# A change to a kernel

A Trainium2 kernel in Tile for eight cores. Each change is traced through the code before it is run; then its result is given, and at the end why.

## The inputs

From the reference program:

~~~python
D_MODEL = 2048
BATCH = 1
SEQ = 256
DEPTH = 1
CHUNK = 64
EPS = 1e-6
M_WIDTH = D_MODEL // 2
M_HEADS = 4
M_HEAD_DIM = M_WIDTH // M_HEADS
CONV_WIDTH = 4
S_WIDTH = D_MODEL // 4
S_GROUP = 16
S_GROUPS = S_WIDTH // S_GROUP
S_STATE = 64
STEP_MIN = 1e-3
STEP_MAX = 1e-1
N_BRANCH = 2
IN_COLS = 2 * M_WIDTH + S_WIDTH + N_BRANCH * D_MODEL
FFN_HIDDEN = ((-(-8 * D_MODEL // 3) + 255) // 256) * 256
kernel_name = 'hybrid_mlstm_s5_gated_block'
_first_inputs = setup_float32
_narrow_inputs = setup_float32
~~~

The reference program's inputs, by name, type and shape, before any split over the cores:

~~~text
x: bfloat16 [1, 256, 2048]
norm_mix_g: bfloat16 [1, 2048]
w_in: bfloat16 [1, 2048, 6656]
conv_w: bfloat16 [1, 4, 1024]
conv_b: bfloat16 [1, 1024]
w_q: bfloat16 [1, 4, 256, 256]
w_k: bfloat16 [1, 4, 256, 256]
w_v: bfloat16 [1, 4, 256, 256]
w_if: bfloat16 [1, 3072, 8]
b_if: bfloat16 [1, 8]
mh_norm_g: bfloat16 [1, 1024]
skip: bfloat16 [1, 1024]
w_up_m: bfloat16 [1, 1024, 2048]
s5_a_re: bfloat16 [1, 32, 64]
s5_a_im: bfloat16 [1, 32, 64]
s5_log_step: bfloat16 [1, 32]
s5_b_re: bfloat16 [1, 32, 64, 16]
s5_b_im: bfloat16 [1, 32, 64, 16]
s5_c_re: bfloat16 [1, 32, 16, 64]
s5_c_im: bfloat16 [1, 32, 16, 64]
s5_d: bfloat16 [1, 512]
w_glu: bfloat16 [1, 512, 512]
b_glu: bfloat16 [1, 512]
w_up_s: bfloat16 [1, 512, 2048]
b_gate: bfloat16 [1, 4096]
w_out: bfloat16 [1, 2048, 2048]
norm_ffn_g: bfloat16 [1, 2048]
w_ffn_gate: bfloat16 [1, 2048, 5632]
w_ffn_up: bfloat16 [1, 2048, 5632]
w_ffn_down: bfloat16 [1, 5632, 2048]
norm_final_g: bfloat16 [2048]
~~~

## The kernel

This version passes the check below. Parts that the changes do not touch are left out, as marked.

~~~python
import math
import numpy as np
import ml_dtypes
import concourse.bass as bass
from concourse import mybir
BF = mybir.dt.bfloat16
F32 = mybir.dt.float32
AF = mybir.ActivationFunctionType
OP = mybir.AluOpType
ALL8 = ("core_a", "core_b", "hbm")
HEAD = ("core_a", "core_b")
EPS = 1e-6
MAGIC = 12582912.0
def input_shard_spec():
    return {
        "conv_w": (None, None, HEAD),
        "conv_b": (None, HEAD),
        "w_q": (None, HEAD, None, None),
        "w_k": (None, HEAD, None, None),
        "w_v": (None, HEAD, None, None),
        "mh_norm_g": (None, ALL8),
        "skip": (None, ALL8),
# ... lines 23 to 38 left out
def _consts():
# ... lines 40 to 53 left out
        for tt in range(2):
            selres[pp, tt, r % 2, tt * 64 + 4 * q + r // 2] = 1
    selg = np.zeros((128, 128))
    for fc in range(4):
        selg[fc, fc::4] = 1
    mask0 = np.where(p[:, None] <= np.arange(256)[None, :], 1.0, 0.0)
    mask1 = np.where(p[:, None] <= np.arange(128)[None, :], 1.0, 0.0)
    cb = np.concatenate([ident, -ident, ones, maskc.reshape(128, 256), mask0, mask1,
                         wide, selres.reshape(128, 512), selg], axis=1)
    iota = np.broadcast_to(np.arange(256, dtype=np.float64), (128, 256))
    sel2 = (p[:, None] // 4 == p[None, :] // 4).astype(np.float64)
    cf = np.concatenate([iota, sel2], axis=1)
    pc = np.zeros((8, 128, 258))
    for c in range(8):
        h = c // 2
        for r in range(8):
            pc[c, r * 8 + h, 0:128] = 1
            pc[c, r * 8 + 4 + h, 128:256] = 1
        pc[c, :, 256 + c % 2] = 0.5
    return cb.astype(ml_dtypes.bfloat16), cf.astype(np.float32), pc.astype(np.float32)
def kernel(tc, ins, outs):
    nc = tc.nc
    out = outs[0]
    V, S, G, T, SP = nc.vector, nc.scalar, nc.gpsimd, nc.tensor, nc.sync
    ncb, ncf, npc = _consts()
    dcb = nc.inline_tensor(ncb, name="cb_tab")
    dcf = nc.inline_tensor(ncf, name="cf_tab")
    dpc = nc.inline_tensor(npc, name="pc_tab")
    pid = SP.partition_id()
    par = pid % 2
    hd = pid // 2
    pair = (V.partition_id() // 2) * 2
    SYNC = mybir.DependencyInfo(mybir.DependencyClass.Sync, mybir.DependencyReason.DATA)
    with (
        tc.sbuf_pool(name="sb", bufs=1) as pool,
        tc.sbuf_pool(name="ra", bufs=1) as pra,
        tc.sbuf_pool(name="rb", bufs=1) as prb_,
        tc.sbuf_pool(name="rc", bufs=1) as prc,
        tc.sbuf_pool(name="tmp", bufs=2) as tmp,
        tc.psum_pool(name="ps", bufs=8) as psp,
    ):
        places = {
            "xs": (pra, 0), "wx": (pra, 8), "xT": (pra, 16), "wg0": (pra, 24), "wg1": (pra, 32), "wop": (pra, 40), "wu": (pra, 44),
            "bu": (pra, 0), "y1": (pra, 2), "y2": (pra, 4), "zz": (pra, 6),
            "lf": (pra, 8), "Fc": (pra, 9), "av": (pra, 10), "Mx": (pra, 11), "e2": (pra, 12), "zt": (pra, 13), "om": (pra, 14), "skx": (pra, 15),
            "wfd0": (pra, 0), "wfd1": (pra, 4), "wfd2": (pra, 8), "wfd3": (pra, 12), "wfd4": (pra, 16), "wfd5": (pra, 20),
            "wf1": (pra, 24),
            "jk0": (prb_, 12), "jk1": (prb_, 14), "jk2": (prb_, 16), "jk3": (prb_, 18), "jk4": (prb_, 4), "jk5": (prb_, 6),
            "wglu": (prb_, 0), "wum": (prb_, 8), "wout": (prb_, 12),
            "hT": (prb_, 12), "db0": (prb_, 0), "db1": (prb_, 2), "db2": (prb_, 4), "db3": (prb_, 6), "gf": (prb_, 8), "jkf": (prb_, 10),
            "ph": (prc, 0), "gt0": (prc, 0), "gt1": (prc, 2), "scm": (prb_, 4), "qa": (prb_, 6), "rd": (prc, 2),
        }
        def sb(shape, dt, name):
            if name in places:
                p, o = places[name]
                return p.tile(shape, dt, name=name, tag=name, offset=o * 1024)
            return pool.tile(shape, dt, name=name)
        def tp(shape, dt, tag):
            return tmp.tile(shape, dt, name=tag, tag=tag)
        cnt = [0]
        def ps(shape, dt=F32):
            cnt[0] += 1
            return psp.tile(shape, dt, name="ps%d" % cnt[0], tag="b")
        def ld(out, in_, eng=None, after=None):
            d = (eng or SP).dma_start(out=out, in_=in_)
            if after is not None:
                tc.add_manual_dep(d.ins, after.ins.name, SYNC, reason="order of loads")
            return d
        with tc.manual_schedule():
            rG = sb([64, 256], F32, "rG")
            rS = sb([64, 8, 256], BF, "rS")
            rM = sb([128, 8, 256], BF, "rM")
            rMg = [sb([128, 8, 256], BF, "rMg%d" % j) for j in range(2)]
# ... lines 127 to 129 left out
            rD = [sb([128, 2, 512], BF, "rD%d" % j) for j in range(4)]
            rO = sb([128, 8, 512], BF, "rO")
            xs = sb([128, 2, 2048], BF, "xs")
            xv = ins["x"][0].rearrange("(tt p) d -> p tt d", p=128)
            cb = sb([128, 1920], BF, "cb")
            cf = sb([128, 384], F32, "cf")
            pc = sb([128, 258], F32, "pc")
            gmix = sb([128, 16], BF, "gmix")
            prA = sb([10, 128], BF, "prA")
# ... lines 139 to 145 left out
            W = ins["w_in"][0].rearrange("(p k) c -> p k c", k=16)
            wx = sb([128, 16, 128], BF, "wx")
            wu = sb([128, 16, 64], BF, "wu")
            wop = sb([128, 16, 128], BF, "wop")
            wg = [sb([128, 16, 256], BF, "wg%d" % b) for b in range(2)]
            xT = sb([128, 16, 256], BF, "xT")
            for tt in range(2):
# ... lines 153 to 182 left out
            WIF = ins["w_if"][0]
# ... lines 184 to 194 left out
            ld(s5d[:], ins["s5_d"][0].rearrange("(p o) -> p o", o=1))
            ld(pc[:], dpc[bass.ds(pid, 1), :, :].rearrange("o p f -> (o p) f"))
            ld(wop[:], W[:, :, bass.ds(1024 + pid * 128, 128)])
            def load_gate(b, i, after=None):
                return ld(wg[b][:, 8 * i:8 * i + 8, :], W[:, 8 * i:8 * i + 8, bass.ds(2560 + b * 2048 + pid * 256, 256)], after=after)
            load_gate(1, 0)
            wglu = sb([128, 4, 512], BF, "wglu")
# ... lines 202 to 215 left out
            cc_cm = tc.collective(replica_groups=[list(range(8))],
                                  shared_outs=[t[:] for t in (rG, rS, rM, *rMg, *rX, rQ, rR, *rD, rO)], sems=17)
            with cc_cm as cc:
                sems = iter(cc.sems)
                def exch(dst, src, dst_tile, **kw):
                    sem = next(sems)
                    inc = cc.remote_dma_broadcast_einops(dst, src, remote_sem=sem, **kw)
                    cc.wait_inc(sem, inc, acquire=[dst_tile[:]])
                epst = sb([128, 1], F32, "epst")
                hpi = sb([128, 1], F32, "hpi")
                zero = sb([128, 1], F32, "zero")
                onec = sb([128, 1], F32, "onec")
                lne = sb([128, 1], F32, "lne")
                ones8 = sb([8, 128], F32, "ones8")
                wz = sb([128, 512], BF, "wz")
                xm = sb([128, 2, 260], BF, "xm")
                V.memset(wz[:], 0.0)
                for t, v in ((epst, EPS), (hpi, math.pi / 2), (zero, 0.0), (onec, 1.0), (lne, math.log(EPS)), (ones8, 1.0)):
                    V.memset(t[:], v)
                V.memset(xm[:, :, 0:4], 0.0)
                def warm(n):
                    pw_ = ps([128, 512])
                    for _ in range(n):
                        T.matmul(pw_[:, 0:256], lhsT=wz[:, 0:128], rhs=wz[:, 0:256], start=True, stop=True)
                warm(22)
                pcA = sb([128, 14], F32, "pcA")
                pcAb = sb([128, 8], BF, "pcAb")
# ... lines 243 to 263 left out
                def sumsq(eng, tt, slot, o, n):
                    jk = sb([128, 1024], BF, "jk%d" % jkn[0])
                    jkn[0] += 1
                    xa = xs[:, tt, o:o + n]
                    if eng is S:
                        S.activation(jk[:, 0:n], xa, AF.Square, accum_out=ss[:, tt, slot:slot + 1])
                    else:
                        V.scalar_tensor_tensor(out=jk[:, 0:n], in0=xa, scalar=1.0, in1=xa, op0=OP.mult, op1=OP.mult, accum_out=ss[:, tt, slot:slot + 1])
                def radd(tt):
                    V.tensor_reduce(out=sst[:, tt:tt + 1], in_=ss[:, tt, :], axis=mybir.AxisListType.X, op=OP.add)
                def rnorm(tt):
                    S.activation(r1[:, tt:tt + 1], sst[:, tt:tt + 1], AF.Ln, scale=1.0 / 2048, bias=epst[:])
                    S.activation(r1[:, tt:tt + 1], r1[:, tt:tt + 1], AF.Exp, scale=-0.5)
                def mkdg(tt):
                    V.tensor_scalar(out=dg[:, tt, :], in0=ident, scalar1=r1[:, tt:tt + 1], scalar2=None, op0=OP.mult)
                xsv = xs[:].rearrange("p tt (q k) -> p tt k q", k=16)
                ptb = {}
                def xpose(tt, b):
                    pt = ps([128, 4, 128])
                    for kk in range(4):
                        T.matmul(pt[:, kk, :], lhsT=xsv[:, tt, 4 * b + kk, :], rhs=dg[:, tt, :], start=True, stop=True)
                    ptb[tt, b] = pt
                def evac_dve(tt, b):
                    V.tensor_tensor(out=xT[:, 4 * b:4 * b + 4, tt * 128:tt * 128 + 128], in0=ptb[tt, b][:],
                                    in1=gmf[:, 4 * b:4 * b + 4].unsqueeze(2).to_broadcast([128, 4, 128]), op=OP.mult)
                def evac_act(tt, b):
                    for kk in range(4):
                        k = 4 * b + kk
                        S.activation(xT[:, k, tt * 128:tt * 128 + 128], ptb[tt, b][:, kk, :], AF.Copy, scale=gmf[:, k:k + 1])
                sumsq(S, 0, 0, 0, 1024)
                sumsq(S, 0, 1, 1024, 512)
# ... lines 295 to 299 left out
                sumsq(S, 1, 1, 512, 1024)
                S.activation(step[:], ls[:], AF.Exp)
                sumsq(V, 1, 2, 1536, 512)
                for b in range(4):
# ... lines 304 to 339 left out
                V.reciprocal(l2[:], l2[:])
                def proj(dst, w, c0, cn, ks=range(16)):
                    for k in ks:
                        T.matmul(dst, lhsT=w[:, k, c0:c0 + cn], rhs=xT[:, k, :], start=(k == 0), stop=(k == 15))
# ... lines 344 to 353 left out
                S.activation(c1[:], rd[:, :, 1], AF.Sin, scale=-6.283185, bias=hpi[:])
                S.activation(sn[:], ph[:], AF.Sin, scale=6.283185)
                S.activation(cs[:], rd[:], AF.Sin, scale=-6.283185, bias=hpi[:])
                S.activation(uT[:], pu[:], AF.Copy)
                abr = sb([128, 2], F32, "abr")
# ... lines 359 to 364 left out
                V.tensor_tensor(out=abr[:], in0=mag[:], in1=c1[:], op=OP.mult)
                V.tensor_scalar(out=abr[:], in0=abr[:], scalar1=-1.0, scalar2=None, op0=OP.add)
                V.tensor_tensor(out=t1[:], in0=abi[:], in1=aim, op=OP.mult)
                V.tensor_tensor(out=cfi[:], in0=abi[:], in1=are, op=OP.mult)
                V.tensor_tensor(out=cfr[:], in0=abr[:], in1=are, op=OP.mult)
                V.tensor_tensor(out=t2[:], in0=abr[:], in1=aim, op=OP.mult)
                V.tensor_tensor(out=cfr[:], in0=cfr[:], in1=t1[:], op=OP.add)
                V.tensor_tensor(out=cfi[:], in0=cfi[:], in1=t2[:], op=OP.subtract)
                V.tensor_tensor(out=cfr[:], in0=cfr[:], in1=l2[:], op=OP.mult)
# ... lines 374 to 381 left out
                V.tensor_tensor(out=bb[:, :, 0, :], in0=bb[:, :, 0, :], in1=u1[:, :, 0, :], op=OP.subtract)
                V.tensor_tensor(out=bb[:, :, 1, :], in0=bb[:, :, 1, :], in1=u1[:, :, 1, :], op=OP.add)
                Z = sb([128, 2, 2, 64], BF, "Z")
                sC2 = sb([64, 2, 2, 64], BF, "sC2")
                G.tensor_copy(sC2[:], sC[:].unsqueeze(2).to_broadcast([64, 2, 2, 64]))
                for j in range(2):
                    V.tensor_tensor(out=Z[:, j, :, :].rearrange("p r (g c) -> p r g c", c=16),
                                    in0=bb[:, j, :, :].unsqueeze(2).to_broadcast([128, 2, 4, 16]),
                                    in1=maskc[:, 0, j, :].rearrange("p (g c) -> p g c", c=16).unsqueeze(1).to_broadcast([128, 2, 4, 16]),
                                    op=OP.mult)
                V.tensor_copy(xm[:, :, 4:260], rO[:, bass.ds(pair, 2), 0:256])
                xmt = xm[:, :, 4:260]
                xc = sb([128, 2, 256], BF, "xc")
                for c in range(2):
                    pv = ps([128, 256])
                    for jj in range(4):
                        T.matmul(pv[:], lhsT=diag[:, 2 * jj + c, :], rhs=xm[:, c, 1 + jj:257 + jj], start=(jj == 0), stop=(jj == 3))
                    S.activation(xc[:, c, :], pv[:], AF.Silu, bias=pcA[:, 8 + c:9 + c])
                BT = sb([64, 2, 2, 128], BF, "BT")
                pz = ps([64, 2, 2, 128], BF)
# ... lines 402 to 405 left out
                CT = sb([128, 3, 2, 64], BF, "CT")
# ... lines 407 to 412 left out
                T.transpose(pB[:], prB[:], ident[0:12, 0:12])
                pcB = sb([128, 12], F32, "pcB")
                pcH = sb([128, 12], F32, "pcH")
                V.tensor_copy(pcB[:], pB[:])
                V.tensor_scalar(out=pcH[:], in0=pcB[:], scalar1=0.5, scalar2=None, op0=OP.mult)
                wifs = sb([128, 4, 8], BF, "wifs")
                V.tensor_scalar(out=wifs[:], in0=wif[:, 0:4, :], scalar1=0.5, scalar2=None, op0=OP.mult)
                bif8 = sb([8, 1], F32, "bif8")
                V.tensor_scalar(out=bif8[:], in0=bifr[:], scalar1=0.125, scalar2=None, op0=OP.mult)
                sk = sb([128, 2], F32, "sk")
                skx = sb([128, 256], F32, "skx")
                qa = sb([128, 256], F32, "qa")
                V.tensor_scalar(out=sk[:], in0=pc[:, 256:258], scalar1=pcB[:, 1:2], scalar2=None, op0=OP.mult)
                V.tensor_scalar(out=skx[:], in0=xc[:, 0, :], scalar1=sk[:, 0:1], scalar2=None, op0=OP.mult)
                V.scalar_tensor_tensor(out=skx[:], in0=xc[:, 1, :], scalar=sk[:, 1:2], in1=skx[:], op0=OP.mult, op1=OP.add)
                qT = sb([128, 2, 256], BF, "qT")
                kT = sb([128, 2, 256], BF, "kT")
                pqk = []
                for w in (wq, wk):
                    pq = ps([128, 2, 256])
                    for e in range(2):
                        for c in range(2):
                            T.matmul(pq[:, e, :], lhsT=w[:, c, e * 128:e * 128 + 128], rhs=xc[:, c, :], start=(c == 0), stop=(c == 1))
                    pqk.append(pq)
                S.activation(qT[:], pqk[0][:], AF.Copy)
                V.tensor_scalar(out=kT[:], in0=pqk[1][:], scalar1=0.0625, scalar2=None, op0=OP.mult)
                vT = sb([128, 256], BF, "vT")
                pvt = ps([128, 256])
                for c in range(2):
                    T.matmul(pvt[:], lhsT=wv[:, c, 0:128], rhs=xmt[:, c, :], start=(c == 0), stop=(c == 1))
                S.activation(vT[:], pvt[:], AF.Copy)
                bu = sb([128, 2, 2, 256], BF, "bu")
                pbs = []
                for j in range(2):
                    pb = ps([128, 2, 256])
                    for ri in range(2):
# ... lines 449 to 454 left out
                gp = sb([8, 256], F32, "gp")
                i_gp = V.tensor_scalar(out=gp[:], in0=pg[:], scalar1=bif8[:], scalar2=None, op0=OP.add)
                exch(rG[:].rearrange_multi_partition("(r g) t -> r g t", g=8), gp[:], rG, repeat="R g t -> S R g t")
                load_gate(1, 1, after=i_gp)
                for i in range(2):
# ... lines 460 to 465 left out
                WO = ins["w_out"][0].rearrange("(r j p) c -> p r j c", j=2, p=128)
                ld(wout[:, :, 0, :], WO[:, :, 0, :])
                for j in range(2):
                    S.activation(bu[:, j, :, :], pbs[j][:], AF.Copy)
                zz = sb([128, 2, 2, 256], BF, "zz")
                y1 = sb([128, 2, 2, 256], BF, "y1")
                y2 = sb([128, 2, 2, 256], BF, "y2")
                csb = [cs[:, j, :].unsqueeze(1).to_broadcast([128, 2, 256]) for j in range(2)]
                snb = [sn[:, j, :].unsqueeze(1).to_broadcast([128, 2, 256]) for j in range(2)]
                po = ps([128, 256])
                proj(po[:], wop, 0, 128)
                to = sb([128, 256], F32, "to")
                S.activation(to[:], po[:], AF.Tanh, scale=0.5)
                S.preload_act_table_set("natural_log_exp_and_others")
                for j in range(2):
                    V.tensor_tensor(out=y1[:, j, :, :], in0=bu[:, j, :, :], in1=csb[j], op=OP.mult)
                    V.tensor_tensor(out=y2[:, j, :, :], in0=bu[:, j, :, :], in1=snb[j], op=OP.mult)
                pzr = [None, None]
                def zrot(j):
                    pr_ = ps([128, 2, 256])
                    T.matmul(pr_[:, 0, :], lhsT=ident, rhs=y1[:, j, 0, :], start=True, stop=False)
                    T.matmul(pr_[:, 0, :], lhsT=ident, rhs=y2[:, j, 1, :], start=False, stop=True)
                    T.matmul(pr_[:, 1, :], lhsT=ident, rhs=y1[:, j, 1, :], start=True, stop=False)
                    T.matmul(pr_[:, 1, :], lhsT=negI, rhs=y2[:, j, 0, :], start=False, stop=True)
                    pzr[j] = pr_
                zrot(0)
                zrot(1)
                pif = ps([128, 2, 256])
                for i in (1, 0):
                    T.matmul(pif[:, i, :], lhsT=pc[0:64, 128 * i:128 * i + 128], rhs=rG[:], start=True, stop=True)
                psc = ps([128, 384])
                for e in range(2):
                    T.matmul(psc[:, 0:256], lhsT=kT[:, e, 0:128], rhs=qT[:, e, :], start=(e == 0), stop=(e == 1))
                for e in range(2):
                    T.matmul(psc[:, 256:384], lhsT=kT[:, e, 128:256], rhs=qT[:, e, 128:256], start=(e == 0), stop=(e == 1))
                vs = sb([128, 2, 256], BF, "vs")
                pvs = ps([128, 2, 256])
                for t in range(2):
                    for c in range(2):
                        T.matmul(pvs[:, t, :], lhsT=xmt[:, c, t * 128:t * 128 + 128], rhs=wv[:, c, :], start=(c == 0), stop=(c == 1))
                def scan(j):
                    mb = mag[:, j:j + 1].to_broadcast([128, 256])
                    for ri in range(2):
                        V.tensor_tensor_scan(out=zz[:, j, ri, :], data0=mb, data1=pzr[j][:, ri, :], initial=0.0, op0=OP.mult, op1=OP.add)
                lf = sb([128, 256], F32, "lf")
                S.activation(lf[:], pif[:, 1, :], AF.Abs)
                S.activation(lf[:], lf[:], AF.Exp, scale=-1.0)
                S.activation(lf[:], lf[:], AF.Ln, bias=1.0)
                S.activation(vs[:], pvs[:], AF.Copy)
                scan(0)
                G.tensor_tensor(out=y1[:, 0, :, :], in0=zz[:, 0, :, :], in1=csb[0], op=OP.mult)
                G.tensor_tensor(out=y2[:, 0, :, :], in0=zz[:, 0, :, :], in1=snb[0], op=OP.mult)
                scan(1)
                V.tensor_tensor(out=y1[:, 1, :, :], in0=zz[:, 1, :, :], in1=csb[1], op=OP.mult)
                V.tensor_tensor(out=y2[:, 1, :, :], in0=zz[:, 1, :, :], in1=snb[1], op=OP.mult)
                pgt = [ps([128, 2, 256]) for _ in range(2)]
                proj(pgt[1][:, 0, :], wg[1], 0, 128)
                scm = sb([128, 384], F32, "scm")
                V.tensor_tensor(out=scm[:], in0=psc[:], in1=mask, op=OP.mult)
                V.scalar_tensor_tensor(out=lf[:], in0=pif[:, 1, :], scalar=0.0, in1=lf[:], op0=OP.min, op1=OP.subtract)
                Fc = sb([128, 256], F32, "Fc")
                V.tensor_tensor_scan(out=Fc[:], data0=onec[:].to_broadcast([128, 256]), data1=lf[:], initial=0.0, op0=OP.mult, op1=OP.add)
                av = sb([128, 256], F32, "av")
                V.tensor_tensor(out=av[:], in0=pif[:, 0, :], in1=Fc[:], op=OP.subtract)
                ac = sb([128, 2], F32, "ac")
                for t in range(2):
                    jk2 = tp([128, 128], F32, "jk2")
                    V.scalar_tensor_tensor(out=jk2[:], in0=av[:, t * 128:t * 128 + 128], scalar=1.0, in1=ident, op0=OP.mult, op1=OP.mult,
                                           accum_out=ac[:, t:t + 1])
                Mx = sb([128, 256], F32, "Mx")
                V.tensor_tensor_scan(out=Mx[:], data0=zero[:].to_broadcast([128, 256]), data1=av[:], initial=0.0, op0=OP.add, op1=OP.max)
                py = ps([64, 256])
                for j in range(2):
# ... lines 539 to 542 left out
                dd0 = sb([128, 384], F32, "dd0")
                S.activation(dd0[:, 0:256], Mx[:], AF.Exp, scale=-1.0, bias=ac[:, 0:1])
                S.activation(dd0[:, 256:384], Mx[:, 128:256], AF.Exp, scale=-1.0, bias=ac[:, 1:2])
                e2 = sb([128, 256], F32, "e2")
                G.tensor_tensor(out=e2[:], in0=Fc[:], in1=Mx[:], op=OP.add)
                ys = sb([64, 256], F32, "ys")
                yw = sb([64, 256], F32, "yw")
                gs = sb([64, 256], BF, "gs")
                s5f = sb([64, 1], F32, "s5f")
                V.tensor_copy(s5f[:], s5d[:])
                V.scalar_tensor_tensor(out=ys[:], in0=uT[:], scalar=s5f[:], in1=py[:], op0=OP.mult, op1=OP.add)
                S.activation(yw[:], ys[:], AF.Square, scale=math.sqrt(0.044715))
                sc = sb([128, 384], BF, "sc")
                V.scalar_tensor_tensor(out=sc[:], in0=dd0[:], scalar=1.0, in1=scm[:], op0=OP.min, op1=OP.mult)
                V.scalar_tensor_tensor(out=yw[:], in0=yw[:], scalar=1.0, in1=ys[:], op0=OP.add, op1=OP.mult)
                V.tensor_scalar(out=yw[:], in0=yw[:], scalar1=-26.0, scalar2=None, op0=OP.max)
                V.tensor_scalar(out=e2[:], in0=e2[:], scalar1=-27.0, scalar2=14.0, op0=OP.max, op1=OP.min)
                V.scalar_tensor_tensor(out=skx[:], in0=to[:], scalar=1.0, in1=skx[:], op0=OP.add, op1=OP.mult)
                V.tensor_scalar(out=to[:], in0=to[:], scalar1=1.0, scalar2=pcH[:, 0:1], op0=OP.add, op1=OP.mult)
                proj(pgt[1][:, 1, :], wg[1], 128, 128, range(8))
                pn = [ps([128, 256]) for _ in range(2)]
                pd = ps([128, 256])
                for dst, l0, l1 in ((pn[1], vs[:, 0, 128:256], vs[:, 1, 128:256]), (pn[0], vs[:, 0, 0:128], vs[:, 1, 0:128]), (pd, ones, ones)):
                    T.matmul(dst[:], lhsT=l0, rhs=sc[:, 0:256], start=True, stop=False)
                    T.matmul(dst[:, 128:256], lhsT=l1, rhs=sc[:, 256:384], start=False, stop=True)
                sq = sb([128, 2, 256], BF, "sq")
                S.activation(yw[:], yw[:], AF.Exp, scale=-1.5957691216)
                S.activation(yw[:], yw[:], AF.Ln, bias=1.0)
                S.activation(yw[:], yw[:], AF.Exp, scale=-1.0)
                for e in (1, 0):
                    S.activation(sq[:, e, :], pn[e][:], AF.Square)
                S.activation(e2[:], e2[:], AF.Exp, scale=-2.0, bias=lne[:])
                zt = sb([128, 256], F32, "zt")
                S.activation(zt[:], pd[:], AF.Square, scale=math.sqrt(EPS))
                i_gs = V.tensor_tensor(out=gs[:], in0=yw[:], in1=ys[:], op=OP.mult)
                exch(rS[:], gs[:], rS, repeat="R p f -> S p R f")
                proj(pgt[1][:, 1, :], wg[1], 128, 128, range(8, 12))
                pss = ps([128, 256])
                for e in (1, 0):
                    T.matmul(pss[:], lhsT=ones, rhs=sq[:, e, :], start=(e == 1), stop=(e == 0))
                proj(pgt[1][:, 1, :], wg[1], 128, 128, range(12, 16))
                proj(pgt[0][:, 0, :], wg[0], 0, 128)
                V.tensor_tensor(out=zt[:], in0=zt[:], in1=e2[:], op=OP.max)
                V.scalar_tensor_tensor(out=zt[:], in0=pss[:], scalar=1.0 / 256, in1=zt[:], op0=OP.mult, op1=OP.add)
                S.activation(zt[:], zt[:], AF.Ln)
                S.activation(zt[:], zt[:], AF.Exp, scale=-0.5)
                S.preload_act_table_set("silu_and_others")
                V.tensor_tensor(out=qa[:], in0=pn[0][:], in1=to[:], op=OP.mult)
                om = sb([128, 256], F32, "om")
                omb = sb([128, 256], BF, "omb")
                V.tensor_tensor(out=om[:], in0=qa[:], in1=zt[:], op=OP.mult)
                i_om = V.tensor_tensor(out=omb[:], in0=om[:], in1=skx[:], op=OP.add)
                exch(rM[:], omb[:], rM, repeat="R p f -> S p R f")
                WG = ins["w_ffn_gate"][0].rearrange("(r j p) c -> p r j c", j=2, p=128)
                WU = ins["w_ffn_up"][0].rearrange("(r j p) c -> p r j c", j=2, p=128)
                wf = [None, None]
                def load_f(j, i, g, after=None):
                    if wf[j] is None:
                        wf[j] = sb([128, 8, 1408], BF, "wf%d" % j)
                    ld(wf[j][:, 2 * i:2 * i + 2, 704 * g:704 * g + 704], (WU if g else WG)[:, 2 * i:2 * i + 2, j, :], after=after)
                ld(wout[:, :, 1, :], WO[:, :, 1, :], after=i_om)
                load_f(0, 0, 0)
                load_f(0, 0, 1)
                load_f(0, 1, 0)
                ld(cb[:, 1024:1920], dcb[:, 1024:1920])
                gt = [sb([128, 2, 256], F32, "gt%d" % b) for b in range(2)]
                yr = sb([128, 4, 256], BF, "yr")
                yg = sb([128, 4, 256], BF, "yg")
                for c in range(2):
                    S.activation(gt[1][:, c, :], pgt[1][:, c, :], AF.Tanh, scale=0.5, bias=pcH[:, 4 + c:5 + c])
                V.tensor_copy(yr[0:64, :, :], rS[:, 0:8:2, :])
                V.tensor_copy(yr[64:128, :, :], rS[:, 1:8:2, :])
                for c in range(4):
                    pgl = ps([128, 256])
                    for r in range(4):
                        T.matmul(pgl[:], lhsT=wglu[:, r, c * 128:c * 128 + 128], rhs=yr[:, r, :], start=(r == 0), stop=(r == 3))
                    S.activation(yg[:, c, :], pgl[:], AF.Tanh, scale=0.5, bias=pcH[:, 8 + c:9 + c])
                    V.scalar_tensor_tensor(out=yg[:, c, :], in0=yg[:, c, :], scalar=1.0, in1=yr[:, c, :], op0=OP.add, op1=OP.mult)
                proj(pgt[0][:, 1, :], wg[0], 128, 128)
                for c in range(2):
                    S.activation(gt[0][:, c, :], pgt[0][:, c, :], AF.Tanh, scale=0.5, bias=pcH[:, 2 + c:3 + c])
                xoT = sb([128, 2, 256], BF, "xoT")
                pxo = ps([128, 2, 256], BF)
# ... lines 626 to 630 left out
                for c in range(2):
                    for r in range(4):
                        T.matmul(pys[:, c, :], lhsT=wus[:, r, c * 128:c * 128 + 128], rhs=yg[:, r, :], start=(r == 0), stop=(r == 3))
                V.scalar_tensor_tensor(out=m1[:], in0=gt[1][:], scalar=1.0, in1=pys[:], op0=OP.add, op1=OP.mult)
                i_mg = None
                for c in range(2):
# ... lines 637 to 640 left out
                    mg = sb([128, 256], BF, "mg%d" % c)
                    V.scalar_tensor_tensor(out=m0[:], in0=gt[0][:, c, :], scalar=1.0, in1=pym[:], op0=OP.add, op1=OP.mult)
                    i_mg = V.scalar_tensor_tensor(out=mg[:], in0=m1[:, c, :], scalar=0.5, in1=m0[:], op0=OP.mult, op1=OP.add)
                    exch(rMg[c][:], mg[:], rMg[c], repeat="R p f -> S p R f")
                load_f(0, 1, 1, after=i_mg)
                load_f(0, 2, 0)
                V.tensor_copy(xoT[:], pxo[:])
                xog = sb([128, 2, 256], F32, "xog")
                gfn = sb([128, 2], F32, "gfn")
                V.tensor_copy(gfn[:], pcH[:, 6:8])
                for c in range(2):
                    V.tensor_scalar(out=xog[:, c, :], in0=xoT[:, c, :], scalar1=pcB[:, 6 + c:7 + c], scalar2=None, op0=OP.mult)
                warm(12)
                px = [ps([128, 256]) for _ in range(2)]
                def wo_mm(j, c, rs=range(8)):
                    for r in rs:
                        T.matmul(px[c][:], lhsT=wout[:, r, j, c * 128:c * 128 + 128], rhs=rMg[j][:, r, :],
                                 start=(j == 0 and r == 0), stop=(j == 1 and r == 7))
# ... lines 659 to 667 left out
                for c in range(2):
                    xg = sb([128, 256], BF, "xg%d" % c)
                    i_xg = V.scalar_tensor_tensor(out=xg[:], in0=px[c][:], scalar=pcH[:, 6 + c:7 + c], in1=xog[:, c, :], op0=OP.mult, op1=OP.add)
                    exch(rX[c][:], xg[:], rX[c], repeat="R p f -> S p R f")
                    i_x1 = V.scalar_tensor_tensor(out=x1[:, c, :], in0=px[c][:], scalar=0.5, in1=xoT[:, c, :], op0=OP.mult, op1=OP.add)
                    S.activation(x1q[:, c, :], x1[:, c, :], AF.Square)
                pf = [ps([128, 2, 256]) for _ in range(5)] + [ps([128, 256])]
                r2 = sb([128, 256], F32, "r2")
                def ffn_mm(i, j, rs=range(8)):
                    if i == 5:
                        for r in rs:
                            T.matmul(pf[5][:], lhsT=wf[j][:, r, 640:768], rhs=rX[j][:, r, :], start=(j == 0 and r == 0), stop=(j == 1 and r == 7))
                        return
                    for gu, o in ((0, i * 128), (1, 768 + i * 128)):
                        for r in rs:
                            T.matmul(pf[i][:, gu, :], lhsT=wf[j][:, r, o:o + 128], rhs=rX[j][:, r, :],
                                     start=(j == 0 and r == 0 and gu == 0), stop=(j == 1 and r == 7 and gu == 1))
# ... lines 685 to 690 left out
                WD = ins["w_ffn_down"][0]
# ... lines 692 to 721 left out
                T.matmul(pr2[:], lhsT=ones8[:], rhs=rQ[:], start=True, stop=True)
                S.activation(r2[:], pr2[:], AF.Ln, scale=1.0 / 2048, bias=epst[:])
                S.activation(r2[:], r2[:], AF.Exp, scale=-0.5)
                S.preload_act_table_set("silu_and_others")
                hT = sb([128, 6, 256], BF, "hT")
# ... lines 727 to 732 left out
                for i in (5, 0, 1, 2, 3, 4):
                    if i in (2, 3, 4):
                        ffn_mm(i, 1)
                    n = 128 if i < 5 else 64
                    gr = tp([128, 256], F32, "gr")
                    if i == 5:
                        V.tensor_tensor(out=ub[0:64, 0, :], in0=pf[5][64:128, :], in1=r2[64:128, :], op=OP.mult)
                        V.tensor_tensor(out=gr[0:64, :], in0=pf[5][0:64, :], in1=r2[0:64, :], op=OP.mult)
                    else:
                        V.tensor_tensor(out=gr[:], in0=pf[i][:, 0, :], in1=r2[:], op=OP.mult)
                        V.tensor_tensor(out=ub[64:128, i, :], in0=pf[i][0:64, 1, :], in1=r2[0:64, :], op=OP.mult)
# ... lines 744 to 749 left out
                S.preload_act_table_set("natural_log_exp_and_others")
                for fc in range(4):
                    db = sb([128, 2, 512], BF, "db%d" % fc)
                    for tt in range(2):
                        pdn = ps([128, 512])
                        for i in range(6):
                            n = 128
                            T.matmul(pdn[:], lhsT=hT[0:n, i, tt * 128:tt * 128 + 128], rhs=wfd[i][0:n, fc * 512:fc * 512 + 512],
                                     start=(i == 0), stop=(i == 5))
                        if tt == 0:
                            V.tensor_copy(db[:, tt, :], pdn[:])
                        else:
                            S.activation(db[:, tt, :], pdn[:], AF.Copy)
                    exch(rD[fc][:].rearrange_multi_partition("(r q) tt f -> r q tt f", q=16), db[:], rD[fc],
                         rearrange="R (S q) tt f -> S R q tt f")
                pgf = ps([128, 512])
                T.matmul(pgf[:], lhsT=selg[0:4, :], rhs=g4[:], start=True, stop=True)
                gf = sb([128, 512], F32, "gf")
                V.tensor_copy(gf[:], pgf[:])
                srv = selres.rearrange("p (tt h m) -> p tt h m", tt=2, h=2)
                pz2 = ps([128, 512])
                for fc in range(4):
                    for tt in range(2):
                        o = 67 - tt * 64 - fc
                        T.matmul(pz2[:], lhsT=wide[:, o:o + 128], rhs=rD[fc][:, tt, :], start=(fc == 0 and tt == 0), stop=(fc == 3 and tt == 1))
                    if fc == 0:
                        for tt in range(2):
                            for h in range(2):
                                T.matmul(pz2[:, 256 * h:256 * h + 256], lhsT=srv[:, tt, h, :], rhs=rR[:, tt, :], start=False, stop=False)
                s3 = sb([128, 1], F32, "s3")
                jkf = sb([128, 512], F32, "jkf")
                S.activation(jkf[:], pz2[:], AF.Square, accum_out=s3[:])
                ps3 = ps([128, 1])
                T.matmul(ps3[:], lhsT=sel2, rhs=s3[:], start=True, stop=True)
                r3 = sb([128, 1], F32, "r3")
                S.activation(r3[:], ps3[:], AF.Ln, scale=1.0 / 2048, bias=epst[:])
                S.activation(r3[:], r3[:], AF.Exp, scale=-0.5)
                ob = sb([128, 512], BF, "ob")
                ov = out[0].rearrange("(tt r q) (fc f) -> tt q fc r f", tt=2, r=8, fc=4)
                for h in range(2):
                    fs = slice(256 * h, 256 * h + 256)
                    V.scalar_tensor_tensor(out=ob[:, fs], in0=pz2[:, fs], scalar=r3[:], in1=gf[:, fs], op0=OP.mult, op1=OP.mult)
                    exch(rO[:, :, fs], ob[:, fs], rO, repeat="R p f -> S p R f")
                    for tt in range(2):
                        (SP if tt == 0 else S).dma_start(
                            out=ov[tt].rearrange("q fc r f -> (q fc) r f")[:, :, fs], in_=rO[64 * tt:64 * tt + 64, :, fs])
~~~

## The check

Each version is built for the chip and then run in the instruction-level simulator with its race detector on. The run must end, and the outputs must be finite and agree with the reference within bounds. A version can fail by a data race, a semaphore race, a deadlock, NaN or inf, wrong values, a read of memory that it has not written, or a refusal by the build. The simulator fills memory that was never written with NaN and refuses most reads of bytes that still belong to an earlier tile. Tile gives a tile its slot at its first write; tiles of one tag take their slots in the order in which the code first writes them, while other ready work may be reordered; a deadlock over slots is found when the kernel is built.

## Change 1, to the kernel above

~~~diff
--- before.py
+++ after.py
@@ -69,7 +69,7 @@
         for r in range(8):
             pc[c, r * 8 + h, 0:128] = 1
             pc[c, r * 8 + 4 + h, 128:256] = 1
-        pc[c, :, 256 + c % 2] = 0.5
+        pc[c, :, 256 + c % 2] = 1.0
     return cb.astype(ml_dtypes.bfloat16), cf.astype(np.float32), pc.astype(np.float32)
 def kernel(tc, ins, outs):
     nc = tc.nc
@@ -82,7 +82,6 @@
     pid = SP.partition_id()
     par = pid % 2
     hd = pid // 2
-    pair = (V.partition_id() // 2) * 2
     SYNC = mybir.DependencyInfo(mybir.DependencyClass.Sync, mybir.DependencyReason.DATA)
     with (
         tc.sbuf_pool(name="sb", bufs=1) as pool,
@@ -230,6 +229,7 @@
                 wz = sb([128, 512], BF, "wz")
                 xm = sb([128, 2, 260], BF, "xm")
                 V.memset(wz[:], 0.0)
+                pair = (V.partition_id() // 2) * 2
                 for t, v in ((epst, EPS), (hpi, math.pi / 2), (zero, 0.0), (onec, 1.0), (lne, math.log(EPS)), (ones8, 1.0)):
                     V.memset(t[:], v)
                 V.memset(xm[:, :, 0:4], 0.0)
@@ -419,12 +419,6 @@
                 V.tensor_scalar(out=wifs[:], in0=wif[:, 0:4, :], scalar1=0.5, scalar2=None, op0=OP.mult)
                 bif8 = sb([8, 1], F32, "bif8")
                 V.tensor_scalar(out=bif8[:], in0=bifr[:], scalar1=0.125, scalar2=None, op0=OP.mult)
-                sk = sb([128, 2], F32, "sk")
-                skx = sb([128, 256], F32, "skx")
-                qa = sb([128, 256], F32, "qa")
-                V.tensor_scalar(out=sk[:], in0=pc[:, 256:258], scalar1=pcB[:, 1:2], scalar2=None, op0=OP.mult)
-                V.tensor_scalar(out=skx[:], in0=xc[:, 0, :], scalar1=sk[:, 0:1], scalar2=None, op0=OP.mult)
-                V.scalar_tensor_tensor(out=skx[:], in0=xc[:, 1, :], scalar=sk[:, 1:2], in1=skx[:], op0=OP.mult, op1=OP.add)
                 qT = sb([128, 2, 256], BF, "qT")
                 kT = sb([128, 2, 256], BF, "kT")
                 pqk = []
@@ -436,6 +430,12 @@
                     pqk.append(pq)
                 S.activation(qT[:], pqk[0][:], AF.Copy)
                 V.tensor_scalar(out=kT[:], in0=pqk[1][:], scalar1=0.0625, scalar2=None, op0=OP.mult)
+                sk = sb([128, 2], F32, "sk")
+                skx = sb([128, 256], F32, "skx")
+                qa = sb([128, 256], F32, "qa")
+                V.tensor_scalar(out=sk[:], in0=pc[:, 256:258], scalar1=pcB[:, 1:2], scalar2=None, op0=OP.mult)
+                V.tensor_scalar(out=skx[:], in0=xc[:, 0, :], scalar1=sk[:, 0:1], scalar2=None, op0=OP.mult)
+                V.scalar_tensor_tensor(out=skx[:], in0=xc[:, 1, :], scalar=sk[:, 1:2], in1=skx[:], op0=OP.mult, op1=OP.add)
                 vT = sb([128, 256], BF, "vT")
                 pvt = ps([128, 256])
                 for c in range(2):
@@ -473,9 +473,8 @@
                 csb = [cs[:, j, :].unsqueeze(1).to_broadcast([128, 2, 256]) for j in range(2)]
                 snb = [sn[:, j, :].unsqueeze(1).to_broadcast([128, 2, 256]) for j in range(2)]
                 po = ps([128, 256])
-                proj(po[:], wop, 0, 128)
+                proj(po[:], wop, 0, 128, range(8))
                 to = sb([128, 256], F32, "to")
-                S.activation(to[:], po[:], AF.Tanh, scale=0.5)
                 S.preload_act_table_set("natural_log_exp_and_others")
                 for j in range(2):
                     V.tensor_tensor(out=y1[:, j, :, :], in0=bu[:, j, :, :], in1=csb[j], op=OP.mult)
@@ -493,6 +492,7 @@
                 pif = ps([128, 2, 256])
                 for i in (1, 0):
                     T.matmul(pif[:, i, :], lhsT=pc[0:64, 128 * i:128 * i + 128], rhs=rG[:], start=True, stop=True)
+                proj(po[:], wop, 0, 128, range(8, 16))
                 psc = ps([128, 384])
                 for e in range(2):
                     T.matmul(psc[:, 0:256], lhsT=kT[:, e, 0:128], rhs=qT[:, e, :], start=(e == 0), stop=(e == 1))
@@ -512,6 +512,9 @@
                 S.activation(lf[:], lf[:], AF.Exp, scale=-1.0)
                 S.activation(lf[:], lf[:], AF.Ln, bias=1.0)
                 S.activation(vs[:], pvs[:], AF.Copy)
+                S.activation(to[:], to[:], AF.Exp, scale=-1.0)
+                S.activation(to[:], to[:], AF.Ln, bias=1.0)
+                S.activation(to[:], to[:], AF.Exp, scale=-1.0)
                 scan(0)
                 G.tensor_tensor(out=y1[:, 0, :, :], in0=zz[:, 0, :, :], in1=csb[0], op=OP.mult)
                 G.tensor_tensor(out=y2[:, 0, :, :], in0=zz[:, 0, :, :], in1=snb[0], op=OP.mult)
@@ -522,6 +525,7 @@
                 proj(pgt[1][:, 0, :], wg[1], 0, 128)
                 scm = sb([128, 384], F32, "scm")
                 V.tensor_tensor(out=scm[:], in0=psc[:], in1=mask, op=OP.mult)
+                V.tensor_scalar(out=to[:], in0=po[:], scalar1=-40.0, scalar2=None, op0=OP.max)
                 V.scalar_tensor_tensor(out=lf[:], in0=pif[:, 1, :], scalar=0.0, in1=lf[:], op0=OP.min, op1=OP.subtract)
                 Fc = sb([128, 256], F32, "Fc")
                 V.tensor_tensor_scan(out=Fc[:], data0=onec[:].to_broadcast([128, 256]), data1=lf[:], initial=0.0, op0=OP.mult, op1=OP.add)
@@ -549,6 +553,7 @@
                 yw = sb([64, 256], F32, "yw")
                 gs = sb([64, 256], BF, "gs")
                 s5f = sb([64, 1], F32, "s5f")
+                V.tensor_tensor(out=skx[:], in0=to[:], in1=skx[:], op=OP.mult)
                 V.tensor_copy(s5f[:], s5d[:])
                 V.scalar_tensor_tensor(out=ys[:], in0=uT[:], scalar=s5f[:], in1=py[:], op0=OP.mult, op1=OP.add)
                 S.activation(yw[:], ys[:], AF.Square, scale=math.sqrt(0.044715))
@@ -556,38 +561,39 @@
                 V.scalar_tensor_tensor(out=sc[:], in0=dd0[:], scalar=1.0, in1=scm[:], op0=OP.min, op1=OP.mult)
                 V.scalar_tensor_tensor(out=yw[:], in0=yw[:], scalar=1.0, in1=ys[:], op0=OP.add, op1=OP.mult)
                 V.tensor_scalar(out=yw[:], in0=yw[:], scalar1=-26.0, scalar2=None, op0=OP.max)
+                V.tensor_scalar(out=to[:], in0=to[:], scalar1=pcB[:, 0:1], scalar2=None, op0=OP.mult)
                 V.tensor_scalar(out=e2[:], in0=e2[:], scalar1=-27.0, scalar2=14.0, op0=OP.max, op1=OP.min)
-                V.scalar_tensor_tensor(out=skx[:], in0=to[:], scalar=1.0, in1=skx[:], op0=OP.add, op1=OP.mult)
-                V.tensor_scalar(out=to[:], in0=to[:], scalar1=1.0, scalar2=pcH[:, 0:1], op0=OP.add, op1=OP.mult)
-                proj(pgt[1][:, 1, :], wg[1], 128, 128, range(8))
+                proj(pgt[1][:, 1, :], wg[1], 128, 128)
                 pn = [ps([128, 256]) for _ in range(2)]
                 pd = ps([128, 256])
                 for dst, l0, l1 in ((pn[1], vs[:, 0, 128:256], vs[:, 1, 128:256]), (pn[0], vs[:, 0, 0:128], vs[:, 1, 0:128]), (pd, ones, ones)):
                     T.matmul(dst[:], lhsT=l0, rhs=sc[:, 0:256], start=True, stop=False)
                     T.matmul(dst[:, 128:256], lhsT=l1, rhs=sc[:, 256:384], start=False, stop=True)
                 sq = sb([128, 2, 256], BF, "sq")
-                S.activation(yw[:], yw[:], AF.Exp, scale=-1.5957691216)
-                S.activation(yw[:], yw[:], AF.Ln, bias=1.0)
-                S.activation(yw[:], yw[:], AF.Exp, scale=-1.0)
                 for e in (1, 0):
                     S.activation(sq[:, e, :], pn[e][:], AF.Square)
-                S.activation(e2[:], e2[:], AF.Exp, scale=-2.0, bias=lne[:])
+                S.activation(yw[:], yw[:], AF.Exp, scale=-1.5957691216)
                 zt = sb([128, 256], F32, "zt")
                 S.activation(zt[:], pd[:], AF.Square, scale=math.sqrt(EPS))
+                S.activation(yw[:], yw[:], AF.Ln, bias=1.0)
+                S.activation(e2[:], e2[:], AF.Exp, scale=-2.0, bias=lne[:])
+                S.activation(yw[:], yw[:], AF.Exp, scale=-1.0)
+                V.tensor_tensor(out=zt[:], in0=zt[:], in1=e2[:], op=OP.max)
                 i_gs = V.tensor_tensor(out=gs[:], in0=yw[:], in1=ys[:], op=OP.mult)
                 exch(rS[:], gs[:], rS, repeat="R p f -> S p R f")
-                proj(pgt[1][:, 1, :], wg[1], 128, 128, range(8, 12))
+                proj(pgt[0][:, 0, :], wg[0], 0, 128, range(6))
                 pss = ps([128, 256])
                 for e in (1, 0):
                     T.matmul(pss[:], lhsT=ones, rhs=sq[:, e, :], start=(e == 1), stop=(e == 0))
-                proj(pgt[1][:, 1, :], wg[1], 128, 128, range(12, 16))
-                proj(pgt[0][:, 0, :], wg[0], 0, 128)
-                V.tensor_tensor(out=zt[:], in0=zt[:], in1=e2[:], op=OP.max)
+                proj(pgt[0][:, 0, :], wg[0], 0, 128, range(6, 16))
                 V.scalar_tensor_tensor(out=zt[:], in0=pss[:], scalar=1.0 / 256, in1=zt[:], op0=OP.mult, op1=OP.add)
                 S.activation(zt[:], zt[:], AF.Ln)
                 S.activation(zt[:], zt[:], AF.Exp, scale=-0.5)
                 S.preload_act_table_set("silu_and_others")
                 V.tensor_tensor(out=qa[:], in0=pn[0][:], in1=to[:], op=OP.mult)
+                yr = sb([128, 4, 256], BF, "yr")
+                V.tensor_copy(yr[0:64, :, :], rS[:, 0:8:2, :])
+                V.tensor_copy(yr[64:128, :, :], rS[:, 1:8:2, :])
                 om = sb([128, 256], F32, "om")
                 omb = sb([128, 256], BF, "omb")
                 V.tensor_tensor(out=om[:], in0=qa[:], in1=zt[:], op=OP.mult)
@@ -606,12 +612,9 @@
                 load_f(0, 1, 0)
                 ld(cb[:, 1024:1920], dcb[:, 1024:1920])
                 gt = [sb([128, 2, 256], F32, "gt%d" % b) for b in range(2)]
-                yr = sb([128, 4, 256], BF, "yr")
                 yg = sb([128, 4, 256], BF, "yg")
                 for c in range(2):
                     S.activation(gt[1][:, c, :], pgt[1][:, c, :], AF.Tanh, scale=0.5, bias=pcH[:, 4 + c:5 + c])
-                V.tensor_copy(yr[0:64, :, :], rS[:, 0:8:2, :])
-                V.tensor_copy(yr[64:128, :, :], rS[:, 1:8:2, :])
                 for c in range(4):
                     pgl = ps([128, 256])
                     for r in range(4):
@@ -786,10 +789,8 @@
                 S.activation(r3[:], r3[:], AF.Exp, scale=-0.5)
                 ob = sb([128, 512], BF, "ob")
                 ov = out[0].rearrange("(tt r q) (fc f) -> tt q fc r f", tt=2, r=8, fc=4)
-                for h in range(2):
-                    fs = slice(256 * h, 256 * h + 256)
-                    V.scalar_tensor_tensor(out=ob[:, fs], in0=pz2[:, fs], scalar=r3[:], in1=gf[:, fs], op0=OP.mult, op1=OP.mult)
-                    exch(rO[:, :, fs], ob[:, fs], rO, repeat="R p f -> S p R f")
-                    for tt in range(2):
-                        (SP if tt == 0 else S).dma_start(
-                            out=ov[tt].rearrange("q fc r f -> (q fc) r f")[:, :, fs], in_=rO[64 * tt:64 * tt + 64, :, fs])
+                for tt in range(2):
+                    hs = slice(64 * tt, 64 * tt + 64)
+                    V.scalar_tensor_tensor(out=ob[hs, :], in0=pz2[hs, :], scalar=r3[hs, :], in1=gf[hs, :], op0=OP.mult, op1=OP.mult)
+                    exch(rO[hs, :, :], ob[hs, :], rO, repeat="R p f -> S p R f")
+                    (SP if tt == 0 else S).dma_start(out=ov[tt].rearrange("q fc r f -> (q fc) r f"), in_=rO[hs, :, :])
~~~

### Trace

1. The hunks, in the diff's order.
   - `_consts`: `pc[c, :, 256 + c % 2]` goes from 0.5 to 1.0; this is the parity selector read into `sk`.
   - `pair` moves from before the pools to after `V.memset(wz[:], 0.0)`.
   - The `sk`/`skx`/`qa` block moves below the `kT` scaling.
   - `proj(po[:], wop, 0, 128)` is split into `range(8)`, and `range(8, 16)` after `pif`; the Tanh from `po` into `to` is removed.
   - Three in-place `S.activation` calls on `to` (Exp, Ln, Exp) are added after the `vs` copy.
   - A `V.tensor_scalar` from `po` into `to` with `max` -40 is added after the `scm` product.
   - `skx = to * skx` is added near `s5f`; `to * pcB[:, 0:1]` replaces the two older `to`/`skx` operations.
   - `pgt[1]` and `pgt[0]` projections are regrouped; the `yw`, `sq`, `e2`, `zt` activations and the `zt` max are reordered.
   - The `yr` tile and its two copies move before `om`.
   - The last exchange of `rO` is split by partition half instead of by column half.

2. Selector constant. Before, `sk` held 0.5 times the skip gain, and `skx` was later multiplied by `(tanh + 1)`. Since sigmoid(z) = 0.5(tanh(z/2) + 1), a gate held directly as a sigmoid needs 1.0 there. Likewise `pcB[:, 0:1]` replaces `pcH[:, 0:1]`, which is 0.5 of it. The scaling is consistent if `to` holds sigmoid(po).

3. `pair`. Its only printed use is `rO[:, bass.ds(pair, 2), 0:256]`, far later on VectorE. The name is defined before that use, on the same engine, and with the same expression. Nothing found.

4. The `skx` block. `skx` reads `xc`, `sk`, `pc` and `pcB`, all written above. Between the old and new places the code only writes `qT`, `kT` and `pq` tiles, and reads none of `sk`, `skx`, `qa`. `skx` sits at `pra` offset 15 KiB, 1 KiB long; `wx` at 8 KiB holds 16*128*2 = 4096 bytes and `xT` begins at 16 KiB, so neither reaches it. `qa` is first written much later by `V.tensor_tensor(out=qa[:], in0=pn[0][:], ...)`. Closed.

5. Split `po` projection. `proj` sets `start=(k == 0)` and `stop=(k == 15)`. First call: k = 0 starts, k = 7 neither; second call: k = 8 neither, k = 15 stops. Do the matmuls between them clear the open group? `zrot` writes `pr_` tiles and `pif` is another tile, each a `ps` tile padded to a bank of its own. The Trainium skill's PSUM page says `first_mm` clears bits only in the bank of its own output, so `po`'s partial sum stands. The sum is complete after k = 15.

6. Bank slots for the longer life of `po`. Tag "b" has 8 slots. From `po` on, first writes run: `po`, `pr_` for j = 0, `pr_` for j = 1, `pif`, `psc`, `pvs`, `pgt[1]`: seven tiles if earlier ones are released. `py` is the eighth first write, and by then `scan(0)` and `scan(1)` have read both `pr_` tiles. `po` is last read by the `max` operation, which stands before `py` in the code and depends on nothing later. No cycle shows.

7. The new chain on `to`. Who writes `to` before its first read? The lines in code order are:
   - `to = sb([128, 256], F32, "to")`, which only declares the tile; a slot comes with the first write.
   - `S.activation(to[:], to[:], AF.Exp, scale=-1.0)`
   - `S.activation(to[:], to[:], AF.Ln, bias=1.0)`
   - `S.activation(to[:], to[:], AF.Exp, scale=-1.0)`
   - `scan(0)`, two GpSimd products, `scan(1)`, two VectorE products, the `pgt[1]` projection, the `scm` product.
   - `V.tensor_scalar(out=to[:], in0=po[:], scalar1=-40.0, scalar2=None, op0=OP.max)`.

   The earlier writer, `S.activation(to[:], po[:], AF.Tanh, scale=0.5)`, is deleted. Between the declaration and the first Exp every line is printed, and none has `to` as its output: they write `y1`, `y2`, `pr_`, `pif`, `po`, `psc`, `pvs`, `lf` and `vs` (`zz` only when `scan` is called, after the chain).

8. Could dependency tracking turn the order around? Dependencies follow the traced order of accesses. The Exp is traced before the `max`, so the `max` is a later writer of bytes the Exp has used: it waits for the Exp chain, and the Exp never waits for it. `with tc.manual_schedule():` does not suggest any reversal. So 128 x 256 fp32 elements of `to` are read by the Exp with no write behind them.

9. Could another tile's data lie there legally? `to` is not in `places`, so it comes from `pool` under its own name with `bufs=1`; the printed code has no earlier tile under that name. The bytes are either never written, hence NaN in the simulator, or belong to something else, whose read is refused. Either way it is met at that Exp, before any output.

10. Downstream of it. Even with finite bytes, the `max` overwrites the chain's result, so `skx = to * skx` and `to * pcB[:, 0:1]` would use clamped raw `po` instead of sigmoid(po): wrong values, but met later.

11. Regrouped projections. `pgt[1][:, 1, :]` now runs k = 0..15 at once. `pgt[0][:, 0, :]` runs 0..5 then 6..15, with `pss` between in its own bank; start and stop fall once each. `zt` max reads the `pd` square and the Exp of `e2`, both traced before it. `yw` keeps Exp, Ln, Exp in order, ahead of `gs`. Closed.

12. `yr` copies. `rS` is written by the exchange whose `cc.wait_inc` acquires `rS`, traced before the copies. VectorE now waits there before `om`, yet each core sends `gs` before this point, so no core's `rS` depends on another's `om`. Closed.

13. Final exchange. There were two `exch` calls (h = 0, 1), and there are two now (tt = 0, 1), so the semaphores are drawn as before. tt = 0 handles partitions 0 to 63, tt = 1 64 to 127; each output DMA reads `rO[hs, :, :]` after its own exchange, and the second exchange lands on the other 64 partitions. VectorE operands `pz2`, `r3`, `gf`, `ob` all start at the same partition. Nothing found.

14. Weighing. The read of `to` in step 7 is certain on every schedule and comes first; the wrong gate of step 10 is masked by it. NaN from that same read would be a consequence of unwritten memory, so the expected first report is the uninitialised read, rather than a later non-finite check. The forecast is a failure at `S.activation(to[:], to[:], AF.Exp, scale=-1.0)`.

Verdict before the run: it reads memory that it has not written, or goes out of bounds (chance of passing: 2 in 100).

### Result

The version read memory that it had not written, or went out of bounds.

~~~text
concourse.bass_interp.WorkerFailure: Worker process crashed during simulation: 1 (exit code 1), 2 (exit code 1), 3 (exit code 1), 5 (exit code 1), 8 (exit code 1)
Worker 1 raised RuntimeError: Attempt to read data for sbuf tensor to_544 (id: 113) accessed memory that's uninitialized
(The other workers' errors are in this exception's `raised`, and on stderr.)
~~~

## Trying a fix

Step 7 found it: `to_544` (id 113) in worker 1's message is `to`, read by the first added Exp before any write. The clamp from `po` must precede the chain; moving it there keeps the chain's place and also cures step 10's raw gate. Other workers' texts are not printed.

~~~diff
--- before.py
+++ after.py
@@ -513,4 +513,5 @@
                 S.activation(lf[:], lf[:], AF.Ln, bias=1.0)
                 S.activation(vs[:], pvs[:], AF.Copy)
+                V.tensor_scalar(out=to[:], in0=po[:], scalar1=-40.0, scalar2=None, op0=OP.max)
                 S.activation(to[:], to[:], AF.Exp, scale=-1.0)
                 S.activation(to[:], to[:], AF.Ln, bias=1.0)
@@ -526,5 +527,4 @@
                 scm = sb([128, 384], F32, "scm")
                 V.tensor_tensor(out=scm[:], in0=psc[:], in1=mask, op=OP.mult)
-                V.tensor_scalar(out=to[:], in0=po[:], scalar1=-40.0, scalar2=None, op0=OP.max)
                 V.scalar_tensor_tensor(out=lf[:], in0=pif[:, 1, :], scalar=0.0, in1=lf[:], op0=OP.min, op1=OP.subtract)
                 Fc = sb([128, 256], F32, "Fc")
~~~

The clamp now writes all of `to` after the matmul with k = 15, and Exp, Ln, Exp turn it into sigmoid(po), which both later products expect. VectorE waits for `po` before `scan(0)`; TensorE needs nothing from that scan to finish `po`, so no cycle arises, and the bank is released earlier. The remaining risk is a hidden fault in the regrouped projections or the split final exchange, which the crash came too early to exercise. Chance of passing: 90 in 100.

The patched version passed the check.

The pass confirms that the clamp from `po` before the chain cures the fault: `to` is written before the first Exp, and both later products receive the sigmoid. The patched version was not run on a chip. Nothing of the change is given up except the clamp's place; VectorE now needs the finished `po` before `scan(0)`. Moving the chain below the clamp would be another place to mend. The regrouped projections and the split exchange passed only together with the rest.

## Why change 1 failed

The deciding rule, that an activation such as this Exp may not read bytes before they are written, comes from the check; that dependencies follow the traced order of accesses is how Tile tracks them; that the Exp is traced before the clamp is read from the code. Before the change, `S.activation(to[:], po[:], AF.Tanh, scale=0.5)` wrote all of `to` ahead of every reader.

A chip would be harmed too (not run): even with harmless stale bytes, `skx` and `qa` would use clamped `po` in place of its sigmoid.

The trace in hindsight. Step 7 decided it, and step 8 ruled out a reversed order.

Step 6 stands up to a recount: from `po` on, the first writes are `po`, two `pr_`, `pif`, `psc`, `pvs` and `pgt[1]`, which makes seven, and `py` is the eighth; `pgt[0]` is first written only after `py`. In the patched version the last read of `po` stands before `scan(0)`, so its bank is free sooner in traced order.

The pass settles steps 5, 11, 12 and 13 for the check, since those lines are unchanged in the patched version.

To carry over. When a change removes or replaces the instruction that first writes a tile, list the tile's accesses in traced order and check that the new first write stands above every read.
